# A change to a kernel

A Trainium2 kernel in raw Bass. Each change is traced through the code before it is run; then its result is given, and at the end why.

## The inputs

From the reference program:

~~~python
D_MODEL = 1024
BATCH = 1
SEQ = 256
DEPTH = 1
FOX_HEADS = 8
FOX_HEAD_DIM = 128
FOX_WIDTH = FOX_HEADS * FOX_HEAD_DIM
FOX_BLOCK = 128
GDN_HEADS = 8
GDN_HEAD_K = 128
GDN_HEAD_V = 128
GDN_K_WIDTH = GDN_HEADS * GDN_HEAD_K
GDN_V_WIDTH = GDN_HEADS * GDN_HEAD_V
GDN_CONV = 4
GDN_CONV_CH = 2 * GDN_K_WIDTH + GDN_V_WIDTH
GDN_CHUNK = 64
D_FF = 2816
FFN_CONV = 3
EPS = 1e-6
IN_SIZES = (FOX_WIDTH, FOX_WIDTH, FOX_WIDTH, FOX_HEADS,
            GDN_K_WIDTH, GDN_K_WIDTH, GDN_V_WIDTH, GDN_HEADS, GDN_HEADS, GDN_V_WIDTH,
            D_MODEL, D_MODEL)
D_IN = sum(IN_SIZES)
GRID_W = 64
NA_WIDTH = D_MODEL // 2
NA_HEADS = 8
NA_HEAD_DIM = NA_WIDTH // NA_HEADS
WIN_ROWS_MAX = 8
WIN_COLS = 16
POOL_WIDTH = D_MODEL - NA_WIDTH
POOL_WINDOWS = (2, 4, 8, 16)
POOL_GROUPS = len(POOL_WINDOWS)
POOL_GROUP_DIM = POOL_WIDTH // POOL_GROUPS
MIX_WIDTH = NA_WIDTH + POOL_WIDTH
IN_WIDTH = 3 * NA_WIDTH + POOL_WIDTH
D_FF_2 = -(-8 * D_MODEL // (3 * 256)) * 256
def setup_inputs(seed=0):
    out = dict(first_inputs(seed))
    for name, value in second_inputs(seed + 1).items():
        if name != "x":
            out[name + "_2"] = value
    return out
def setup_inputs(seed=0):
    import zlib
    import numpy as np
    out = dict(_drawn_inputs(seed))
    spreads = {}
    factors = {'gdn_norm': 2.929,
     'norm1_g_2': 4.546,
     'q_norm_g_2': 8.0,
     'k_norm_g_2': 8.0,
     'rpb_2': 19.992,
     'pool_scale_2': 5.232,
     'norm2_g_2': 12.524}
    for name, (base, spread) in spreads.items():
        noise = np.random.default_rng([zlib.crc32(name.encode()), seed]).standard_normal(out[name].shape)
        drawn = base * np.exp(spread * noise) if base else spread * noise
        out[name] = __import__('jax').numpy.asarray(drawn.astype(out[name].dtype))
    for name, factor in factors.items():
        out[name] = (out[name] * factor).astype(out[name].dtype)
    return out
~~~

## The kernel

This version passes the check below. Parts that the changes do not touch are left out, as marked.

~~~python
from contextlib import ExitStack
import numpy as np
import concourse.bass as bass
from concourse import mybir
F32 = mybir.dt.float32
F32R = mybir.dt.float32r
ALU = mybir.AluOpType
ACT = mybir.ActivationFunctionType
AX = mybir.AxisListType
P = 128
T = 256
TT = T // P
D = 1024
KD = D // P
HEADS = 8
DH = 128
UNITS = HEADS * TT
FF = 2816
KF = FF // P
# ... lines 20 to 26 stand in the diff
GRID_ROWS = T // GRID
WIN_COLS = 16
RPB_ROWS, RPB_COLS = 15, 31
NA_DIM = 64
NA_W = HEADS * NA_DIM
POOL_WINDOWS = (2, 4, 8, 16)
POOL_REACH = max(POOL_WINDOWS) // 2
BLOCK = 16
NBLK = P // BLOCK
SIZES = (D, D, D, HEADS, D, D, D, HEADS, HEADS, D, D, D)
C_FQ, C_FK, C_FV, C_FF, C_GQ, C_GK, C_GV, C_GA, C_GB, C_GZ, C_GF, C_GG = (sum(SIZES[:i]) for i in range(12))
# ... lines 38 to 42 left out
for _name, _n in (("norm_mix", KD), ("norm_ffn", KD), ("norm1", KD), ("norm2", KD), ("norm_final", KD), ("gconv", 24 * 4),
                  ("fconv", 2 * KF * 3), ("gdn_norm", 1), ("pool_scale", 4), ("qg", 1), ("kg", 1),
# ... lines 45 to 50 left out
for _name, _n in (("ident", P), ("upper", P), ("ones", 4), ("causal", P), ("decay_mask", P),
# ... lines 52 to 59 left out
DOWN_ORDER = [(k, c) for k in range(0, KF - 6, HALF) for c in range(2)] + [(k, c) for c in range(2) for k in (16, 20)]
def panels():
    out = []
    def add(product, x, fm, w, k0, kt, c0):
        out.append((product, x, "fm" if fm else "tm", w, k0, kt, c0, PW))
    def add_wide(product, x, w, k0, kt, c0, apart=PW):
        out.append((product, x, "wide", w, k0, kt, c0, apart))
    for k in (0, HALF):
        for j in range(2):
            add(("k", j), "mix", True, "w_in", k, HALF, C_GK + j * PW)
    for i, (kind, j) in enumerate(CONV_ORDER):
        c0 = {"k": C_GK, "q": C_GQ, "v": C_GV, "z": C_GZ}[kind]
        if kind == "z":
            add_wide((kind, j), "mix", "w_in", HALF * CONV_ORDER[:i].count((kind, j)), HALF, c0 + j * WIDE)
        else:
            add((kind, j), "mix", True, "w_in", 0, KD, c0 + j * PW)
    for j in range(2):
        for k in (0, HALF):
            add_wide(("fv", j), "mix", "w_in", k, HALF, C_FV + j * WIDE)
    for j in range(4):
        for kind, c0 in (("fq", C_FQ), ("fk", C_FK)):
            add((kind, j), "mix", True, "w_in", 0, KD, c0 + j * PW)
    for kind, x, w, c0 in (("gate_f", "mix", "w_in", C_GF), ("gate_g", "mix", "w_in", C_GG),
                           ("branch_f", "yf", "w_branch_fox", 0), ("branch_g", "yg", "w_branch_gdn", 0)):
        for j in range(4):
            add((kind, j), x, True, w, 0, KD, c0 + j * PW)
# ... lines 86 to 111 left out
PLAN = panels()
HALVES = [(i, k, min(n, p[5] - k)) for i, p in enumerate(PLAN) for n in (2 if p[2] == "wide" else HALF,)
# ... lines 114 to 151 left out
def build(nc, a, out, scratch_a, scratch_x, scratch_c):
    ctx = ExitStack()
    with ctx:
        def sem(name):
            return ctx.enter_context(nc.semaphore(name))
# ... lines 157 to 160 left out
        xhi, xlo = x_halves[:, 0], x_halves[:, 1]
        raw = [at(f"panel_raw{i}", [P, KD * PW], 3 + i) for i in range(3)]
        whi = [at(f"panel_hi{i}", [P, HALF * PW], 6 + i / 2, F32R) for i in range(4)]
        wlo = [at(f"panel_lo{i}", [P, HALF * PW], 8 + i / 2, F32R) for i in range(4)]
# ... lines 165 to 232 left out
        st = small("stats", [P, 176])
# ... lines 234 to 249 left out
        def PR(name):
            lo, hi = PARAMS[name]
            return prm[:, lo:hi]
        ident, upper, ones = C("ident"), C("upper"), C("ones")[:, 0:1].broadcast_to([P, P])
# ... lines 254 to 256 left out
        rsq, half_rsq = st[:, 120:124], st[:, 124:126]
# ... lines 258 to 267 left out
        beta_u = st[:, 16:32]
        gc_u = st[:, 32:48]
        egc_u = st[:, 48:64]
        kdec_s = st[:, 64:72]
        s_u, inv_rk = st[:, 72:88], st[:, 160:176]
        ss_k, ss_q = st[:, 88:104], st[:, 104:120]
        nst = st[:, 48:48 + 32].rearrange("p (h c) -> p h c", c=4)
        def col2(i):
            return slice(i * PW, (i + 1) * PW)
        def wide(i):
            return slice(i * WIDE, (i + 1) * WIDE)
        def four_units(b):
            return slice(4 * b, 4 * b + 4)
        def fox_stats(hh):
            return st[:, 128 + 4 * hh:130 + 4 * hh], st[:, 130 + 4 * hh:132 + 4 * hh]
# ... lines 283 to 301 left out
        def qk_sums(j):
            return st[:, 16 * (1 + j):16 * (2 + j)]
        def fconv(s, j, c, back):
            w = PARAMS["fconv"][0] + (s * KF + 2 * j + c) * 3 + 2 - back
            return prm[:, w:w + 1]
        def gconv(p, c, back):
            w = PARAMS["gconv"][0] + (8 * KINDS[p[0]] + 2 * p[1] + c) * 4 + 3 - back
            return prm[:, w:w + 1]
        TOK = {"k": tok_k, "v": tok_v}
        def conv_rows(c):
            kind, j = CONVS[c]
            return (kT if kind == "k" else qT)[:, four_units(j), :].rearrange("p (f t) d -> p f (t d)", t=2)
        s_x = [[sem(f"x_landed{m}_{c}") for c in range(2)] for m in range(TT)]
# ... lines 315 to 320 stand in the diff
        s_minus_half, s_zeros = sem("minus_half_set"), sem("zeros_set")
        s_sq_act, s_sq_dve = sem("row_squares_by_act"), sem("row_squares_by_dve")
        s_gained = [sem(f"gained_h{c}") for c in range(2)]
        s_msum, s_mean, s_rms, s_rms2 = sem("square_sums"), sem("square_means"), sem("row_rms"), sem("row_rms_products")
        s_prm = sem("params_scaled")
        s_h_act, s_h_dve = sem("h_scaled_by_act"), sem("h_scaled_by_dve")
        s_xhi = sem("x_hi_turned")
# ... lines 328 to 367 left out
        rings = {"few": [0, 1], "fox": [2, 3], "side": [4, 5, 6, 7], "gemm": [0, 1, 2, 3]}
# ... lines 369 to 375 left out
        def bank_of(key):
            return banks[place[key][0]]
        def room(key):
            n, use = place[key]
            return [(s_emptied[n], use)] if use else []
        def filled(key):
            return s_filled[place[key][0]], fill[key]
        def empties(key):
            return s_emptied[place[key][0]]
        def emptied(key):
            n, use = place[key]
            return s_emptied[n], use + 1
        def will_fill(key):
            n = place[key][0]
            times[n] += 1
            fill[key] = times[n]
            return s_filled[n]
# ... lines 393 to 400 left out
        def side(key):
            return bank_for("side", key)
# ... lines 403 to 406 left out
        weights = {"w_in": a["w_in"][0], "w_branch_fox": a["w_branch_fox"][0], "w_branch_gdn": a["w_branch_gdn"][0],
# ... lines 408 to 410 left out
        def w_rows(w, k0, kt, c0, n):
            return w[k0 * P:(k0 + kt) * P, c0:c0 + n].rearrange("(k p) c -> p k c", p=P)
        def panel_view(flat, how, k0, kt):
            n = WIDE if how == "wide" else PW
            return flat[:, k0 * n:(k0 + kt) * n].rearrange("p (k c) -> p k c", c=n)
        def raw_view(i, k0, kt):
            return panel_view(raw[i % 3], PLAN[i][2], k0 + (HALF if i == 3 else 0), kt)
        def raw_landed(i):
            return (s_raw_4th, 16) if i == 3 else (s_raw[i % 3], LANDED[i])
# ... lines 420 to 422 left out
        X_OF = {"mix": (xhi, xlo), "ffn": (xhi, xlo), "norm1": (xhi, xlo), "norm2": (xhi, xlo), "yf": (yfh, yfl),
                "yg": (ygh, ygl), "y": (yh, yl), "act": (acth, actl), "act2": (acth, actl), "na": (mixh, mixl),
                "pooled": (mixh, mixl)}
        def x_ready(x, kx):
            j = kx // 2
            if x in ("mix", "ffn", "norm1", "norm2"):
# ... lines 429 to 445 left out
        def tensor_program(e):
            def mm(o, l, r, start=True, stop=True):
                return e.matmul(o, l, r, start=start, stop=stop, skip_group_check=True)
            waited = set()
            def gemm(n):
                i, k0, kt = HALVES[n - 1]
                key, x, how, _, kp, _, _, _ = PLAN[i]
                first, last = n - 1 == FIRST_HALF[key], n == END[key]
                two = how in ("wide", "hl")
                targets = [(*key, 0), (*key, 1)] if two else [key]
                if first:
                    for target in targets:
# ... lines 458 to 474 stand in the diff
                            mm(o, hi[:, k, js], x_halves[:, :, kx, :], begin and k == 0, False)
                            i_ = mm(o[:, 0:T], lo[:, k, js], xh[:, kx, :], False, last and k == kt - 1)
                            continue
                        for m, (xx, ww) in enumerate(((xh, hi), (xl, hi), (xh, lo))):
                            l, r = (ww[:, k, js], xx[:, kx, :]) if how == "fm" else (xx[:, kx, js], ww[:, k, :])
                            i_ = mm(o, l, r, begin and k == 0 and m == 0, last and k == kt - 1 and m == 2)
                    if two and last and j == 0:
                        i_.then_inc(will_fill(targets[0]), 1)
                i_.then_inc(s_half, 1)
            def turn_x(x, j):
                key = ("turn", x, j)
                b3 = pairs(side(key))
                for s, v in room(key):
                    e.wait_ge(s, v)
                for k in range(2):
                    for m in range(TT):
                        f = 2 * j + k
                        i_ = e.transpose(b3[:, k, m * P:(m + 1) * P], h[:, m, f * P:(f + 1) * P], ident)
                i_.then_inc(will_fill(key), 1)
            def row_factor(x, order):
                key = ("row", x)
                bank = side(key)
                for s, v in room(key):
                    e.wait_ge(s, v)
                e.wait_ge(s_rms, order)
                for m in range(TT):
                    i_ = e.transpose(bank[:, m * P:(m + 1) * P], rsq[:, m:m + 1].broadcast_to([P, P]), ident)
                i_.then_inc(will_fill(key), 1)
            def conv_turn(c):
                key = ("conv_turn", c)
                b4 = units(side(key))
                src = conv_rows(c) if CONVS[c][0] == "k" else conv_tmp[SEQ.index(CONVS[c]) % 4]
                for s, v in room(key):
                    e.wait_ge(s, v)
                e.wait_ge(s_gated, c + 1)
                for f in range(2):
                    for t in range(TT):
                        i_ = e.transpose(b4[:, 2 * f + t, :], src[:, f, t * P:(t + 1) * P], ident)
                i_.then_inc(will_fill(key), 1)
            def q_sums(c):
                key = ("q_sums", c)
                bank = side(key)
                for s, v in room(key):
# ... lines 518 to 526 left out
                i_.then_inc(will_fill(key), 1)
            def gates_pe(stage):
                key = ("gates", stage)
                bank = side(key)
                for s, v in room(key):
                    e.wait_ge(s, v)
                if stage == 0:
                    e.wait_ge(s_sm_lo, 1)
                    for k in range(KD):
                        for m, (xx, ww) in enumerate(((xhi, wsmh), (xlo, wsmh), (xhi, wsml))):
                            i_ = mm(bank[0:SMALL, 0:T], ww[:, k, :], xx[:, k, :], k == 0 and m == 0,
                                    k == KD - 1 and m == 2)
                if stage == 1:
                    e.wait_ge(*emptied(("gates", 0)))
                    for m in range(TT):
                        i_ = e.transpose(bank[:, m * SMALL:(m + 1) * SMALL], gateT[:, m * P:(m + 1) * P],
                                         ident[0:SMALL, 0:SMALL])
# ... lines 544 to 550 left out
                if stage == 3:
                    for b0, c0 in ((0, 0), (256, 8)):
                        mm(bank[0:8, b0:b0 + 128], lg0[:, c0:c0 + 8], upper)
# ... lines 554 to 556 left out
                i_.then_inc(will_fill(key), 1)
            def turn_units(name, src, b):
# ... lines 559 to 564 left out
                i_.then_inc(will_fill(key), 1)
            def products_kk(name, rhs, b):
# ... lines 567 to 572 left out
                i_.then_inc(will_fill(key), 1)
            def px_16(b):
# ... lines 575 to 583 left out
                i_.then_inc(will_fill(key), 1)
            def xp_16(b):
# ... lines 586 to 594 left out
                i_.then_inc(will_fill(key), 1)
            def x_turn(b):
# ... lines 597 to 605 left out
                i_.then_inc(will_fill(key), 1)
            def px_32(b):
# ... lines 608 to 616 left out
                i_.then_inc(will_fill(key), 1)
            def xp_32(b):
# ... lines 619 to 627 left out
                i_.then_inc(will_fill(key), 1)
            def px_64(b):
# ... lines 630 to 637 left out
                i_.then_inc(will_fill(key), 1)
            def xp_64(b):
# ... lines 640 to 647 left out
                i_.then_inc(will_fill(key), 1)
            def x_turn2(b):
# ... lines 650 to 656 left out
                i_.then_inc(will_fill(key), 1)
            def four(name, b, terms):
# ... lines 659 to 666 left out
                i_.then_inc(will_fill(key), 1)
# ... lines 668 to 698 left out
            def fox_scores(hh):
# ... lines 700 to 706 left out
                mm(bank[:, P:3 * P], qfT[:, hh, P:T], kfT[:, hh, :]).then_inc(will_fill(key), 1)
            def fox_turn(hh):
# ... lines 709 to 715 left out
                i_.then_inc(will_fill(key), 1)
            def fox_values(hh):
# ... lines 718 to 727 left out
                mm(bank[:, P:T], vf[:, 1, vs], pT[:, 2 * P:3 * P], False, True).then_inc(will_fill(key), 1)
            def qk_turn(j, s_):
# ... lines 730 to 737 left out
                i_.then_inc(will_fill(key), 1)
            def na_scores(pair):
                heads = (2 * pair, 2 * pair + 1)
                for hh in heads:
                    side(("na_s", hh))
                    for s, v in room(("na_s", hh)):
# ... lines 744 to 746 left out
                for m in range(TT):
                    for p0, hh in zip((0, NA_DIM), heads):
                        i_ = mm(pairs(bank_of(("na_s", hh)))[:, m, :],
                                q2T[p0:p0 + NA_DIM, pair, m * P:(m + 1) * P], k2T[p0:p0 + NA_DIM, pair, :])
                        if m == TT - 1:
                            i_.then_inc(will_fill(("na_s", hh)), 1)
            def na_turn(hh):
                key = ("na_t", hh)
                c3 = pairs(side(key))
                for s, v in room(key):
                    e.wait_ge(s, v)
                e.wait_ge(s_na_norm, hh + 1)
                for k in range(2):
                    for m in range(TT):
                        i_ = e.transpose(c3[:, k, m * P:(m + 1) * P], na_p[hh % 4][:, m, k * P:(k + 1) * P], ident)
                i_.then_inc(will_fill(key), 1)
            def na_values(pair):
                key = ("na_y", pair)
                bank = side(key)
                for s, v in room(key):
# ... lines 767 to 771 left out
                for k in range(2):
                    for p0, hh in ((0, 2 * pair), (NA_DIM, 2 * pair + 1)):
                        i_ = mm(bank[p0:p0 + NA_DIM, 0:T], v2[:, k, hh * NA_DIM:(hh + 1) * NA_DIM],
                                na_pT[hh % 4][:, k, :], k == 0, k == 1)
                i_.then_inc(will_fill(key), 1)
            def pool_mean(g):
                key = ("pool_m", g)
                bank = side(key)
                for s, v in room(key):
# ... lines 781 to 787 left out
                i_.then_inc(will_fill(key), 1)
            def pool_out(g):
                key = ("pool_y", g)
                bank = side(key)
                for s, v in room(key):
                    e.wait_ge(s, v)
                e.wait_ge(*emptied(("pool_m", g)))
                e.wait_ge(s_wpool, 16)
                mm(bank[:, 0:T], wpool[:, g, :], poolT[:, g, :]).then_inc(will_fill(key), 1)
            e.wait_ge(s_zeros, 1)
            for _ in range(WARM_UP):
                mm(banks[0], zeros[:, 0:P], zeros)
            e.wait_ge(s_ident, 16)
            for j in range(2):
                e.wait_ge(s_h_dve, 2 * j + 2)
                turn_x("mix", j)
            for n in range(1, STEPS + 1):
                gemm(n)
                if n == 1:
                    for j in range(2, 4):
                        e.wait_ge(s_h_act, j - 1)
                        e.wait_ge(s_h_dve, j + 3)
                        turn_x("mix", j)
                if n in (15, 17, 25, 27):
                    gates_pe((15, 17, 25, 27).index(n))
# ... lines 813 to 858 left out
                for x, kind in (("ffn", "out"), ("norm1", "down"), ("norm2", "out2")):
                    for c in range(2):
                        if n == END[kind, c] + 1:
                            for m in range(TT):
                                e.wait_ge(*emptied((kind, c, m)))
                            for j in (2 * c, 2 * c + 1):
                                turn_x(x, j)
                if n == END["out", 1] + 3:
                    row_factor("ffn", 2)
                if n == END["out2", 1] + 3:
                    row_factor("norm2", 5)
# ... lines 870 to 883 left out
        def scalar_program(e):
            def copy(o, i_, scale=1.0):
                return e.activation(o, i_, ACT.Copy, scale=scale)
            def split(n):
                if n > STEPS:
                    return
                i, k0, kt = HALVES[n - 1]
                e.wait_ge(*raw_landed(i))
                if n > 4:
                    e.wait_ge(s_half, n - 4)
                how = PLAN[i][2]
                copy(panel_view(whi[(n - 1) % 4], how, 0, kt), raw_view(i, k0, kt)).then_inc(s_hi, 1)
            def row_squares(sums, src, order):
                if order > 1:
                    e.wait_ge(s_sq_act, order - 1)
                e.activation(norm_junk[0][:, 0:src.shape[-1]], src[:, 0, :], ACT.Square,
                             accum_out=sums).then_inc(s_sq_act, 1)
            def turn_x(x, j, gain):
                b3 = pairs(bank_of(("turn", x, j)))
                e.wait_ge(*filled(("turn", x, j)))
# ... lines 904 to 909 stand in the diff
                copy(norm_row, bank_of(("row", x))[:, 0:T]).then_inc(empties(("row", x)), 1)
            def tmp_free(m):
                if m >= 4:
                    p = SEQ[m - 4]
                    if p[0] == "z":
                        e.wait_ge(*emptied(p))
                    elif p[0] == "v":
# ... lines 917 to 919 left out
            def conv_copy(c):
# ... lines 921 to 924 left out
                copy(conv_tmp[SEQ.index(p) % 4], b3)
                if c >= 4:
                    e.wait_ge(s_gated, c - 3)
                for f in range(2):
                    i_ = copy(conv_acc[c % 4][:, f, :], b3[:, f, :], gconv(p, f, 0))
# ... lines 930 to 933 left out
            def conv_out(c):
# ... lines 935 to 937 left out
                if kind == "k":
                    copy(tok_k[:, four_units(j), :], bank).then_inc(empties(("conv_turn", c)), 1)
                else:
                    e.wait_ge(s_k_scale, 1)
                    for u in range(4):
                        i_ = copy(tok_v[:, 4 * j + u, :], bank[:, u, :], inv_rk[:, 4 * j + u:4 * j + u + 1])
# ... lines 944 to 965 left out
            def zero(o):
                return copy(o, ident[:, 0:o.shape[2]].unsqueeze(1).broadcast_to(o.shape), 0.0)
            def scaled_keys(dst, tile, scales, heads, s_done):
                for hh in heads:
                    copy(dst[:, hh, :], tok_k[:, 2 * hh + tile, :], scales[hh]).then_inc(s_done, 1)
# ... lines 971 to 977 left out
            def turned(name, dst, b):
                e.wait_ge(*filled((name, b)))
                copy(dst[:, four_units(b), :], units(bank_of((name, b)))).then_inc(empties((name, b)), 1)
            def px_16():
                e.wait_ge(*filled(("px", 0, 1)))
                copy(of_pairs(PX[0], 0)[:, units_8(1)], of_16(bank_of(("px", 0, 1)))).then_inc(empties(("px", 0, 1)), 1)
# ... lines 984 to 1000 left out
            def four(name, b, dst, scale=1.0):
                e.wait_ge(*filled((name, b)))
                copy(dst, units(bank_of((name, b))), scale).then_inc(empties((name, b)), 1)
# ... lines 1004 to 1016 left out
            def fox_turned(hh):
# ... lines 1018 to 1020 left out
                copy(fox_pT[hh % 2], bank_of(("fox_t", hh))[:, 0:3 * P]).then_inc(empties(("fox_t", hh)), 1)
            def fox_hi(hh):
                e.wait_ge(*filled(("fox_y", hh)))
                copy(yfh[:, hh, :], bank_of(("fox_y", hh))[:, 0:T]).then_inc(s_yf_hi, 1)
            def fox_project(kind, j):
                e.wait_ge(*product((kind, j)))
                dst, scale = (qfT, float(DH) ** -0.5) if kind == "fq" else (kfT, 1.0)
                copy(dst[:, 2 * j:2 * j + 2, :], pairs(bank_of((kind, j))), scale).then_inc(empties((kind, j)), 1)
# ... lines 1029 to 1032 left out
            def mix_hi(j):
                e.wait_ge(s_mixed, j + 1)
                copy(yh[:, 2 * j:2 * j + 2, :], gate_g[:, 2 * j:2 * j + 2, :]).then_inc(s_y_hi, 1)
# ... lines 1036 to 1047 left out
            def ffn_hi(j):
                e.wait_ge(s_f_mul, j + 1)
                copy(acth[:, 2 * j:2 * j + 2, :], ff_tanh[j % 4]).then_inc(s_f_hi, 1)
            def by_token(kind, j):
                dst = {"qk2": qk2[:, j].rearrange("p t s c -> p t (s c)"), "u2": u2, "v2": v2}[kind]
                e.wait_ge(s_rms2, 3)
                for m in range(TT):
                    e.wait_ge(*product_of((kind, j), m))
                    copy(dst[:, m, :], bank_of((kind, j, m)), rsq[:, 2 + m:3 + m]).then_inc(empties((kind, j, m)), 1)
# ... lines 1057 to 1062 left out
            def qk_turned(j, s_):
# ... lines 1064 to 1066 left out
                dst, gain = (k2T, "kg") if s_ else (q2T, "qg")
                copy(dst[:, 2 * j:2 * j + 2, :], pairs(bank_of(("qk_turn", j, s_))), PR(gain)) \
# ... lines 1069 to 1076 left out
            def na_turned(hh):
# ... lines 1078 to 1080 left out
                copy(na_pT[hh % 4], pairs(bank_of(("na_t", hh)))).then_inc(empties(("na_t", hh)), 1)
            def na_hi(pair):
                e.wait_ge(*filled(("na_y", pair)))
                copy(mixh[:, pair, :], bank_of(("na_y", pair))[:, 0:T]).then_inc(s_na_hi, 1)
            def pool_hi(g):
                e.wait_ge(*filled(("pool_y", g)))
                copy(mixh[:, 4 + g, :], bank_of(("pool_y", g))[:, 0:T], PR("pool_scale")[:, g:g + 1]) \
                    .then_inc(s_pool_hi, 1)
            def ffn2_low(s, j):
                if j >= 2:
                    e.wait_ge(s_g_mul, j - 1)
                for m in range(2):
                    e.wait_ge(*product_of(("up2", s, j), m))
                    copy(ff_acc[j % 2][s][:, m, :], bank_of(("up2", s, j, m))[:, T:2 * T]).then_inc(s_g_low, 1)
# ... lines 1095 to 1099 left out
            def ffn2_hi(j):
                e.wait_ge(s_g_mul, j + 1)
                copy(acth[:, 2 * j:2 * j + 2, :], f2_tanh[j % 4]).then_inc(s_g_hi, 1)
            x_rows = a["x"][0].rearrange("(t p) d -> p t d", p=P)
            for c in range(2):
                e.dma_start(h[:, 1, wide(c)], x_rows[:, 1, wide(c)]).then_inc(s_x[1][c], 16)
            e.dma_start(prm, a["params"]).then_inc(s_params, 16)
# ... lines 1107 to 1114 stand in the diff
            e.wait_ge(s_rms, 1)
            for j in range(2, 4):
                copy(h[:, 0, col2(j)], h[:, 0, col2(j)], rsq[:, 0:1]).then_inc(s_h_act, 1)
# ... lines 1118 to 1123 stand in the diff
                    e.wait_ge(s_small_f, 16)
                    e.wait_ge(s_small_ab, 16)
                    copy(wsmh, wsm).then_inc(s_sm_hi, 1)
                if n == 19:
                    e.wait_ge(s_gv, GV_ABS)
# ... lines 1129 to 1131 left out
                    e.activation(coef[:, 8:16], PR("a_log"), ACT.Exp).then_inc(s_ga, 1)
# ... lines 1133 to 1203 left out
                if n == 76:
                    for b in range(4):
                        e.wait_ge(*filled(("yg", b)))
                        copy(ygh[:, 2 * b:2 * b + 2, :].rearrange("p h (t q) -> p (h t) q", t=2),
                             units(bank_of(("yg", b))), PR("gdn_norm")).then_inc(s_yg_hi, 1)
# ... lines 1209 to 1231 left out
                for x, kind, gain, first in (("ffn", "out", "norm_ffn", 2), ("norm1", "down", "norm1", 4),
                                             ("norm2", "out2", "norm2", 8)):
                    for c in range(2):
# ... lines 1235 to 1243 left out
                        if n == END[kind, c]:
                            e.wait_ge(*emptied((kind, c, 0)))
                            row_squares(row_sums[:, 0, 0, c:c + 1], h[:, :, wide(c)],
                                        first + (2 * c if x == "norm1" else c) + 1)
                if n == END["out", 1] + 3:
                    row_factor("ffn")
                if n == END["out2", 1] + 3:
                    row_factor("norm2")
                if n - 3 in TAIL_AT and TAIL_AT[n - 3] != KF // 2 - 2:
# ... lines 1253 to 1257 left out
                if n == END["up", 1, KF // 2 - 1]:
                    ffn_hi(KF // 2 - 2)
# ... lines 1260 to 1284 left out
        def vector_program(e):
            def split(n):
                if n > STEPS:
                    return
                i, k0, kt = HALVES[n - 1]
                w = (n - 1) % 4
                e.wait_ge(s_hi, n)
                hi, lo = (panel_view(x[w], PLAN[i][2], 0, kt) for x in (whi, wlo))
                e.tensor_tensor(lo, raw_view(i, k0, kt), hi.bitcast(F32),
                                ALU.subtract).then_inc(s_lo, 1)
            def row_squares(sums, src, order):
                if order > 1:
                    e.wait_ge(s_sq_dve, order - 1)
                e.tensor_tensor_reduce(norm_junk[1][:, 0:src.shape[-1]], src[:, 1, :], src[:, 1, :], 1.0, 0.0, ALU.mult,
                                       ALU.add, sums).then_inc(s_sq_dve, 1)
            def row_means(dst, sums, order, squares_done):
                e.wait_ge(s_sq_act, squares_done)
                e.wait_ge(s_sq_dve, squares_done)
                e.tensor_reduce(dst, sums, AX.X, ALU.add).then_inc(s_msum, 1)
                e.wait_ge(s_msum, order)
# ... lines 1305 to 1315 stand in the diff
                acc, tmp = conv_acc[c % 4], conv_tmp[SEQ.index(p) % 4]
                for back in backs:
                    for f in range(2):
                        if back == 1:
                            e.wait_ge(*emptied(p))
                        else:
                            e.wait_ge(s_taps, 6 * c + 2 * (back - 2) + f + 1)
                        e.scalar_tensor_tensor(acc[:, f, back:], tmp[:, f, 0:T - back], gconv(p, f, back),
# ... lines 1324 to 1345 left out
            def decay(b):
                for u in range(4 * b, 4 * b + 4):
                    i_ = e.scalar_tensor_tensor(decayT[:, u, :], gc_row[:, u, :], gc_u[:, u:u + 1], C("decay_mask"),
                                                ALU.subtract, ALU.add)
                i_.then_inc(s_dec_sub, 1)
            def z_silu(j):
                for m in range(TT):
                    e.wait_ge(s_gz_tanh, 2 * j + m + 1)
                    tanh = conv_tmp[SEQ.index(("z", j, m)) % 4].rearrange("p c t -> p (c t)")
                    e.scalar_tensor_tensor(gz[:, m, wide(j)], tanh, 1.0, bank_of(("z", j, m)), ALU.add, ALU.mult) \
                        .then_inc(empties(("z", j, m)), 1)
            def gates_1():
# ... lines 1358 to 1360 left out
                gate_bias = PR("gate_bias").unsqueeze(1).broadcast_to([P, 2, 16])
# ... lines 1362 to 1403 left out
            def gates_sums():
# ... lines 1405 to 1408 left out
                e.tensor_tensor(kdec_s, cum[:, 16:24], cum[:, 0:8], ALU.subtract).then_inc(s_gv, 1)
# ... lines 1410 to 1472 left out
            def xp_64():
                first, second = BLOCKS_64
                for b in range(2):
                    dst = XT[first, units_8(b), second]
                    e.wait_ge(*filled(("xp", 2, b)))
                    e.tensor_tensor(dst, dst, bank_of(("xp", 2, b))[first].rearrange("p (u w) -> p u w", u=8),
                                    ALU.subtract).then_inc(empties(("xp", 2, b)), 1)
# ... lines 1480 to 1486 left out
            def fox_bias(hh):
                nm, _ = fox_stats(hh)
# ... lines 1489 to 1497 left out
            def fox_normalise(hh):
                _, sums = fox_stats(hh)
# ... lines 1500 to 1506 left out
            def fox_lo(hh):
                e.wait_ge(s_yf_hi, hh + 1)
                e.tensor_tensor(yfl[:, hh, :], bank_of(("fox_y", hh))[:, 0:T], yfh[:, hh, :].bitcast(F32),
                                ALU.subtract).then_inc(empties(("fox_y", hh)), 1)
# ... lines 1511 to 1515 left out
            def mix_lo(j):
                e.wait_ge(s_y_hi, j + 1)
                e.tensor_tensor(yl[:, 2 * j:2 * j + 2, :], gate_g[:, 2 * j:2 * j + 2, :],
                                yh[:, 2 * j:2 * j + 2, :].bitcast(F32), ALU.subtract).then_inc(s_y, 1)
# ... lines 1520 to 1535 left out
            def add_scaled_to_h(c):
                for m in range(TT):
                    e.wait_ge(*product_of(("down2", c), m))
                    e.scalar_tensor_tensor(h[:, m, wide(c)], bank_of(("down2", c, m)), half_rsq[:, m:m + 1],
                                           h[:, m, wide(c)], ALU.mult, ALU.add).then_inc(empties(("down2", c, m)), 1)
# ... lines 1541 to 1562 left out
            def ffn_lo(j):
                e.wait_ge(s_f_hi, j + 1)
                e.tensor_tensor(actl[:, 2 * j:2 * j + 2, :], ff_tanh[j % 4], acth[:, 2 * j:2 * j + 2, :].bitcast(F32),
                                ALU.subtract).then_inc(s_f_lo, 1)
# ... lines 1567 to 1570 left out
            def qk_means(j):
                e.wait_ge(s_n_sq, j + 1)
                e.tensor_reduce(qk_sums(j).rearrange("p (t h) -> p t h", t=2), sq2.rearrange(
                    "p t s (h d) -> p t (s h) d", d=NA_DIM), AX.X, ALU.add).then_inc(s_n_ss, 1)
                e.wait_ge(s_n_ss, j + 1)
                e.tensor_scalar(qk_sums(j), qk_sums(j), 1.0 / NA_DIM, EPS, ALU.mult, ALU.add).then_inc(s_n_ms, 1)
            def qk_normalise(j):
                s4 = qk2[:, j].rearrange("p t s (h d) -> p (t s h) d", d=NA_DIM)
                e.wait_ge(s_n_rs, j + 1)
                e.tensor_tensor(s4, s4, qk_sums(j).unsqueeze(2).broadcast_to([P, 16, NA_DIM]), ALU.mult) \
# ... lines 1581 to 1600 left out
            def na_lo(pair):
                e.wait_ge(s_na_hi, pair + 1)
                e.tensor_tensor(mixl[:, pair, :], bank_of(("na_y", pair))[:, 0:T],
                                mixh[:, pair, :].bitcast(F32), ALU.subtract).then_inc(empties(("na_y", pair)), 1)
# ... lines 1605 to 1607 left out
            def pool_lo(g):
                e.wait_ge(s_pool_hi, g + 1)
                e.scalar_tensor_tensor(mixl[:, 4 + g, :], bank_of(("pool_y", g))[:, 0:T], PR("pool_scale")[:, g:g + 1],
                                       mixh[:, 4 + g, :].bitcast(F32), ALU.mult, ALU.subtract) \
                    .then_inc(empties(("pool_y", g)), 1)
            def ffn2_scaled(s, j):
# ... lines 1614 to 1617 left out
                if s == 0:
                    if j == 0:
                        e.wait_ge(*emptied(("row", "norm2")))
# ... lines 1621 to 1627 left out
            def ffn2_lo(j):
                e.wait_ge(s_g_hi, j + 1)
                e.tensor_tensor(actl[:, 2 * j:2 * j + 2, :], f2_tanh[j % 4], acth[:, 2 * j:2 * j + 2, :].bitcast(F32),
                                ALU.subtract).then_inc(s_g_lo, 1)
            e.memset(zeros, 0.0).then_inc(s_zeros, 1)
            for c in range(2):
# ... lines 1634 to 1645 stand in the diff
                e.wait_ge(s_sq_act, c + 1)
            for j in range(2):
# ... lines 1648 to 1654 stand in the diff
            for j in range(2, 4):
                e.tensor_scalar(h[:, 1, col2(j)], h[:, 1, col2(j)], rsq[:, 1:2], None, ALU.mult).then_inc(s_h_dve, 1)
# ... lines 1657 to 1662 stand in the diff
                    e.wait_ge(s_sm_hi, 1)
                    e.tensor_tensor(wsml, wsm, wsmh.bitcast(F32), ALU.subtract).then_inc(s_sm_lo, 1)
                if n == 15:
                    e.wait_ge(*filled(("gates", 0)))
                    e.tensor_copy(gateT, bank_of(("gates", 0))[0:SMALL, 0:T]).then_inc(empties(("gates", 0)), 1)
# ... lines 1668 to 1770 left out
                if n == 65:
                    for m, s in enumerate(UNIT_HALVES):
                        e.wait_ge(s_osq, m + 1)
                        e.tensor_reduce(st[:, s], o_squares[:, s, :], AX.X, ALU.add).then_inc(s_oss, 1)
                if n == 66:
                    e.wait_ge(s_oss, 2)
                    e.wait_ge(s_q_eps, 1)
                    e.scalar_tensor_tensor(st[:, 0:16], st[:, 0:16], 1.0 / DH, ss_q, ALU.mult, ALU.add) \
                        .then_inc(s_o_ms, 1)
                if n == 73:
                    e.wait_ge(s_o_rs, 1)
                    e.wait_ge(s_ogz, 2)
                    for s in UNIT_HALVES:
                        e.tensor_tensor(o_tok[:, s, :], o_tok[:, s, :], per_unit(st[:, s], 8), ALU.mult) \
                            .then_inc(s_on, 1)
                if n == 76:
                    for b in range(4):
# ... lines 1788 to 1790 left out
                        e.scalar_tensor_tensor(lo, units(bank_of(("yg", b))), PR("gdn_norm"), hi.bitcast(F32), ALU.mult,
                                               ALU.subtract).then_inc(empties(("yg", b)), 1)
# ... lines 1793 to 1798 left out
                for j in range(4):
                    if j < 2 and n == END["fv", j]:
                        for m in range(TT):
                            e.wait_ge(*product_of(("fv", j), m))
                            e.tensor_copy(vf[:, m, wide(j)], bank_of(("fv", j, m))).then_inc(empties(("fv", j, m)), 1)
                    if n == min(END["branch_g", j] + 1, END["branch_g", 3]) and j < 3:
                        mix_lo(j)
                    if n == END["branch_f", j]:
                        branch("branch_f", j, gate_f, s_gate_f)
                    if n == END["branch_g", j]:
                        branch("branch_g", j, gate_g, s_gate_g)
                if n == END["branch_g", 3]:
                    mix_lo(3)
                for x, kind, gain, first in (("ffn", "out", "norm_ffn", 2), ("norm1", "down", "norm1", 4),
                                             ("norm2", "out2", "norm2", 8)):
                    turn0 = {"ffn": 4, "norm1": 8, "norm2": 12}[x]
                    if n == END[kind, 0] and x == "ffn":
                        e.wait_ge(s_h_in, 16)
                    for c in range(2):
                        if n == END[kind, c] + 1:
                            if x == "norm1" and c == 0:
                                e.wait_ge(s_gained[0], 1)
                                row_squares(row_sums[:, 1, 1, c:c + 1], norm_gain[c], first + 2 * c + 2)
                            for j in (2 * c, 2 * c + 1):
                                turn_x(x, j, PR(gain), turn0 + j + 1)
                            if x == "norm1" and c == 1:
# ... lines 1825 to 1827 left out
                        if n == END[kind, c]:
                            if x == "norm2":
# ... lines 1830 to 1833 left out
                            row_squares(row_sums[:, 0, 1, c:c + 1], h[:, :, wide(c)],
                                        first + (2 * c if x == "norm1" else c) + 1)
                    if n == END[kind, 1] + 1:
                        S = 2 if x == "norm1" else 1
                        row_means(rsq[:, 0:2 * S].rearrange("p (s m) -> p s m", s=S), row_sums[:, 0:S],
                                  *{"ffn": (2, 4), "norm1": (3, 8), "norm2": (4, 10)}[x])
                        if x == "norm1":
# ... lines 1841 to 1849 left out
                if n - 3 in TAIL_AT and TAIL_AT[n - 3] != KF // 2 - 2:
# ... lines 1851 to 1855 left out
                for s, j in UP_AT.get(n, ()):
                    if j == 0 and s == 0:
                        e.wait_ge(*emptied(("row", "ffn")))
                    ffn_scaled(s, j)
                if n == END["up", 1, KF // 2 - 1]:
                    ffn_lo(KF // 2 - 2)
# ... lines 1862 to 1894 left out
        def pool_program(e):
# ... lines 1896 to 1928 left out
            for n in range(1, STEPS + 1):
# ... lines 1930 to 1935 left out
                if n == 66:
                    e.wait_ge(s_o_ms, 1)
                    power(st[:, 0:16], 16).then_inc(s_o_rs, 1)
# ... lines 1939 to 1977 left out
        def sync_program(e):
            def fetch(i):
                if i >= len(PLAN):
                    return
                _, _, how, w, k0, kt, c0, apart = PLAN[i]
                if i > 3:
                    e.wait_ge(s_lo, LAST_HALF[i - 3] + 1)
                dst = raw_view(i, 0, kt)
                parts = 2 if apart != PW else 1
                n = dst.shape[-1] // parts
                for s in range(parts):
# ... lines 1989 to 1998 stand in the diff
                    fetch(i + 3)
            for n in range(1, STEPS + 1):
                for i in range(len(PLAN)):
                    if LAST_HALF[i] + 1 == n + 3:
                        fetch(i + 3)
                if n == 3:
                    e.dma_start(wsm[:, :, 0:HEADS], w_rows(weights["w_in"], 0, KD, C_FF, HEADS)).then_inc(s_small_f, 16)
                    e.dma_start(wsm[:, :, HEADS:SMALL], w_rows(weights["w_in"], 0, KD, C_GA, 2 * HEADS)) \
# ... lines 2007 to 2026 left out
                if n == 48:
# ... lines 2028 to 2033 left out
                    for m, mat in enumerate((X, XT)):
                        e.wait_ge(s_blk_back[m], 16)
                        for b in range(NBLK):
                            c0 = (b if m else b % 4) * BLOCK
                            e.dma_start(mat[b * BLOCK:(b + 1) * BLOCK, :, c0:c0 + BLOCK],
                                        scratch_x[m, b].rearrange("u s t -> s u t")).then_inc(s_inv_in[m], 16)
                if n == END["branch_g", 3]:
                    e.wait_ge(s_ogz, 2)
                    e.dma_start(h, x_rows).then_inc(s_h_in, 16)
# ... lines 2043 to 2051 left out
                if n == END["up", 1, KF // 2 - 1]:
                    norm_final = a["norm_final"]
                    e.dma_start(gain_final, bass.AP(tensor=norm_final.tensor, offset=norm_final.offset,
                                                    ap=[[0, P], [1, D]])).then_inc(s_gain, 16)
            out_rows = out[0].rearrange("(t p) d -> p t d", p=P)
            for c in range(2):
                for m in range(TT):
                    e.wait_ge(*emptied(("down2", c, m)))
                    e.dma_start(out_rows[:, m, wide(c)], h[:, m, wide(c)]).then_inc(s_out, 16)
# ... lines 2061 to 2101 left out
    for name, v in (("norm_mix", tiles(g("norm_mix")[0])), ("norm_ffn", tiles(g("norm_ffn")[0])),
                    ("norm1", tiles(g("norm1_g_2")[0])), ("norm2", tiles(g("norm2_g_2")[0])),
                    ("norm_final", tiles(g("norm_final"))),
                    ("gconv", g("gdn_conv_w")[0].reshape(4, 24, P).transpose(2, 1, 0).reshape(P, 96)),
                    ("fconv", g("ffn_conv_w")[0].reshape(3, 2 * KF, P).transpose(2, 1, 0).reshape(P, 2 * KF * 3)),
                    ("gdn_norm", g("gdn_norm").T), ("pool_scale", tiles(g("pool_scale_2")[0])),
                    ("qg", np.tile(g("q_norm_g_2")[0], 2)[:, None]), ("kg", np.tile(g("k_norm_g_2")[0], 2)[:, None]),
# ... lines 2109 to 2117 left out
    feed.update(rpb_skew=np.ascontiguousarray(skew), params=params, constants=_constants(), bands=_bands())
# ... lines 2119 to 2128 left out
~~~

## The check

Each version is built for the chip and then run in the instruction-level simulator with its race detector on. The run must end, and the outputs must be finite and agree with the reference within bounds. A version can fail by a data race, a semaphore race, a deadlock, NaN or inf, wrong values, a read of memory that it has not written, or a refusal by the build. The simulator fills memory that was never written with NaN and refuses most reads of bytes that still belong to an earlier tile.

## Change 1, to the kernel above

~~~diff
--- before.py
+++ after.py
@@ -20,7 +20,7 @@
 PW = 256
 WIDE = 2 * PW
 HALF = 4
-WARM_UP = 4
+WARM_UP = 5
 EPS = 1e-6
 NEG = -1e30
 GRID = 64
@@ -315,6 +315,8 @@
         s_ident, s_consts, s_params = sem("identity_landed"), sem("constants_landed"), sem("params_landed")
         s_small_f, s_small_ab = sem("small_f_landed"), sem("small_ab_landed")
         s_raw, s_raw_4th = [sem(f"panel_landed{i}") for i in range(3)], sem("fourth_panel_landed")
+        s_raw_1st, s_hi_1st, s_lo_1st = sem("first_part_landed"), sem("first_part_hi_split"), sem("first_part_lo_split")
+        s_xhi_1st, s_xlo_1st = sem("first_x_hi_turned"), sem("first_x_lo_turned")
         s_hi, s_lo, s_half = sem("half_hi_split"), sem("half_lo_split"), sem("half_multiplied")
         s_filled = [sem(f"bank_filled{i}") for i in range(8)]
         s_emptied = [sem(f"bank_emptied{i}") for i in range(8)]
@@ -458,17 +460,22 @@
                         bank_for(ring_of(key), target)
                 xh, xl = X_OF[x]
                 hi, lo = (panel_view(w[(n - 1) % 4], how, 0, kt) for w in (whi, wlo))
-                e.wait_ge(s_lo, n)
-                for j in range(2):
+                for j, ks, landed in [(j, ks, landed) for ks, landed in
+                                      (((range(2), (s_lo_1st, 1)), (range(2, HALF), (s_lo, 1))) if n == 1 else
+                                       ((range(kt), (s_lo, n)),)) for j in range(2)]:
+                    if j == 0:
+                        e.wait_ge(*landed)
                     js = slice(j * P, (j + 1) * P)
                     if first and j < len(targets):
                         for s, v in room(targets[j]):
                             e.wait_ge(s, v)
                     o = bank_of(targets[j]) if two else bank_of(key)[:, j * 256:(j + 1) * 256]
                     begin = first and (two or j == 0)
-                    for k in range(kt):
+                    for k in ks:
                         kx = kp + k0 + k
-                        if (x, kx // 2) not in waited:
+                        if n == 1 and kx == 0:
+                            e.wait_ge(s_xlo_1st, 1)
+                        elif (x, kx // 2) not in waited:
                             waited.add((x, kx // 2))
                             e.wait_ge(*x_ready(x, kx))
                         if how == "hl":
@@ -904,6 +911,8 @@
                 for k in range(2):
                     f = 2 * j + k
                     i_ = copy(xhi[:, f, :], b3[:, k, :], gain[:, f:f + 1])
+                    if x == "mix" and f == 0:
+                        i_.then_inc(s_xhi_1st, 1)
                 i_.then_inc(s_xhi, 1)
             def row_factor(x):
                 e.wait_ge(*filled(("row", x)))
@@ -1107,8 +1116,11 @@
             for c in range(2):
                 e.wait_ge(s_x[0][c], 16)
                 row_squares(x_sums[:, 0, c:c + 1], h[:, :, wide(c)], c + 1)
-            split(1)
-            e.wait_ge(s_prm, 1)
+            e.wait_ge(s_raw_1st, 16)
+            copy(panel_view(whi[0], "fm", 0, 2), raw_view(0, 0, 2)).then_inc(s_hi_1st, 1)
+            e.wait_ge(*raw_landed(0))
+            copy(panel_view(whi[0], "fm", 2, 2), raw_view(0, 2, 2)).then_inc(s_hi, 1)
+            e.wait_ge(s_params, 16)
             for j in range(2):
                 turn_x("mix", j, PR("norm_mix"))
             split(2)
@@ -1118,6 +1130,7 @@
             split(3)
             for j in range(2, 4):
                 turn_x("mix", j, PR("norm_mix"))
+            e.wait_ge(s_prm, 1)
             for n in range(1, STEPS + 1):
                 split(n + 3)
                 if n == 13:
@@ -1305,11 +1318,16 @@
                 e.tensor_scalar(rsq[:, 0:2], rsq[:, 0:2], 1.0 / D, EPS, ALU.mult, ALU.add).then_inc(s_mean, 1)
             def turn_x(x, j, gain, order):
                 b3 = pairs(bank_of(("turn", x, j)))
-                e.wait_ge(s_xhi, order)
                 for k in range(2):
                     f = 2 * j + k
+                    if order == 1 and k == 0:
+                        e.wait_ge(s_xhi_1st, 1)
+                    else:
+                        e.wait_ge(s_xhi, order)
                     i_ = e.scalar_tensor_tensor(xlo[:, f, :], b3[:, k, :], gain[:, f:f + 1], xhi[:, f, :].bitcast(F32),
                                                 ALU.mult, ALU.subtract)
+                    if order == 1 and k == 0:
+                        i_.then_inc(s_xlo_1st, 1)
                 i_.then_inc(empties(("turn", x, j)), 1)
             def conv_taps(c, backs):
                 p = CONVS[c]
@@ -1634,12 +1652,9 @@
                 e.wait_ge(s_x[1][c], 16)
                 row_squares(x_sums[:, 1, c:c + 1], h[:, :, wide(c)], c + 1)
             row_means(rsq[:, 0:2], x_sums, 1, 2)
-            e.wait_ge(s_params, 16)
-            e.tensor_scalar(PR("gconv"), PR("gconv"), 0.5, None, ALU.mult)
-            e.tensor_scalar(PR("fconv")[:, 0:KF * 3], PR("fconv")[:, 0:KF * 3], 0.5, None, ALU.mult)
-            e.tensor_scalar(PR("gdn_norm"), PR("gdn_norm"), 0.5, None, ALU.mult)
-            e.tensor_tensor(PR("norm1"), PR("norm1"), PR("norm_final"), ALU.mult)
-            e.tensor_scalar(PR("qg"), PR("qg"), float(NA_DIM) ** -0.5, None, ALU.mult).then_inc(s_prm, 1)
+            e.wait_ge(s_hi_1st, 1)
+            e.tensor_tensor(panel_view(wlo[0], "fm", 0, 2), raw_view(0, 0, 2),
+                            panel_view(whi[0], "fm", 0, 2).bitcast(F32), ALU.subtract).then_inc(s_lo_1st, 1)
             e.wait_ge(s_rms, 1)
             for c in range(2):
                 e.wait_ge(s_x[0][c], 16)
@@ -1648,7 +1663,10 @@
                 for m in range(TT):
                     e.tensor_scalar(h[:, m, col2(j)], h[:, m, col2(j)], rsq[:, m:m + 1], None, ALU.mult) \
                         .then_inc(s_h_dve, 1)
-            split(1)
+            e.wait_ge(s_hi, 1)
+            e.tensor_tensor(panel_view(wlo[0], "fm", 2, 2), raw_view(0, 2, 2),
+                            panel_view(whi[0], "fm", 2, 2).bitcast(F32), ALU.subtract).then_inc(s_lo, 1)
+            e.wait_ge(s_params, 16)
             for j in range(2):
                 turn_x("mix", j, PR("norm_mix"), j + 1)
             split(2)
@@ -1657,6 +1675,11 @@
             split(3)
             for j in range(2, 4):
                 turn_x("mix", j, PR("norm_mix"), j + 1)
+            e.tensor_scalar(PR("gconv"), PR("gconv"), 0.5, None, ALU.mult)
+            e.tensor_scalar(PR("fconv")[:, 0:KF * 3], PR("fconv")[:, 0:KF * 3], 0.5, None, ALU.mult)
+            e.tensor_scalar(PR("gdn_norm"), PR("gdn_norm"), 0.5, None, ALU.mult)
+            e.tensor_tensor(PR("norm1"), PR("norm1"), PR("norm_final"), ALU.mult)
+            e.tensor_scalar(PR("qg"), PR("qg"), float(NA_DIM) ** -0.5, None, ALU.mult).then_inc(s_prm, 1)
             for n in range(1, STEPS + 1):
                 split(n + 3)
                 if n == 13:
@@ -1989,10 +2012,13 @@
                     e.dma_start(dst[:, :, s * n:(s + 1) * n], w_rows(weights[w], k0, kt, c0 + s * apart, n)) \
                         .then_inc(raw_landed(i)[0], 16)
             x_rows = a["x"][0].rearrange("(t p) d -> p t d", p=P)
-            for c in range(2):
-                e.dma_start(h[:, 0, wide(c)], x_rows[:, 0, wide(c)]).then_inc(s_x[0][c], 16)
+            e.dma_start(h[:, 0, wide(0)], x_rows[:, 0, wide(0)]).then_inc(s_x[0][0], 16)
             e.dma_start(cst[:, 0:P], a["constants"][:, 0:P]).then_inc(s_ident, 16)
-            for i in range(3):
+            e.dma_start(h[:, 0, wide(1)], x_rows[:, 0, wide(1)]).then_inc(s_x[0][1], 16)
+            _, _, _, w, k0, _, c0, _ = PLAN[0]
+            e.dma_start(raw_view(0, 0, 2), w_rows(weights[w], k0, 2, c0, PW)).then_inc(s_raw_1st, 16)
+            e.dma_start(raw_view(0, 2, 2), w_rows(weights[w], k0 + 2, 2, c0, PW)).then_inc(raw_landed(0)[0], 16)
+            for i in (1, 2):
                 fetch(i)
             for i in range(3):
                 if LAST_HALF[i] + 1 <= 3:
~~~

### Trace

1. The hunks in order.
- `WARM_UP` goes from 4 to 5: one more matmul of `zeros` into `banks[0]`.
- Five new semaphores: `s_raw_1st`, `s_hi_1st`, `s_lo_1st`, `s_xhi_1st`, `s_xlo_1st`.
- `gemm`: for n == 1 the k loop is cut into `range(2)` and `range(2, HALF)`, each run over j = 0, 1. It waits on `s_lo_1st`, `s_lo` and `s_xlo_1st`.
- Scalar `turn_x`: the copy of f = 0 for "mix" increments `s_xhi_1st`.
- Scalar start: `split(1)` becomes two copies into `whi[0]`. The wait on `s_prm` becomes one on `s_params`, and `s_prm` is awaited before the main loop.
- Vector `turn_x`: for order 1 and k = 0 the wait is on `s_xhi_1st`, and `s_xlo_1st` is incremented.
- Vector start: the scalings of `prm` move behind the fourth `turn_x`; `split(1)` becomes two subtractions into `wlo[0]`.
- Sync: the x and identity loads are reordered, and panel 0 comes in two DMAs.

2. DMA of panel 0. `PLAN[0]` is `(("k", 0), "mix", "fm", "w_in", 0, 4, C_GK, 256)`. The first DMA fills `raw_view(0, 0, 2)`, columns 0 to 511 of `raw[0]`, from row blocks 0 and 1. The second fills columns 512 to 1023 from blocks `k0 + 2` and `k0 + 3`. Does `LANDED[0]` still match? An "fm" panel has `parts = 1`, so `fetch(0)` gave 16, and the second DMA gives 16 on `raw_landed(0)[0]`. The first has its own semaphore, so no increment of one can fill the wait of the other, which is the Trainium skill's warning on its DMA page. `fetch(3)` writes `raw[0]` from `k0 + HALF`, columns 1024 on for k0 = 0, clear of both. Matched.

3. x and identity. `s_x[0][0]`, `s_ident` and `s_x[0][1]` each keep one DMA of 16.

4. Scalar split. `e.wait_ge(s_raw_1st, 16)` precedes the copy of blocks 0 and 1; `e.wait_ge(*raw_landed(0))` precedes that of blocks 2 and 3. `s_hi` rises once, so `split(2)` still makes it 2 and vector's `e.wait_ge(s_hi, n)` keeps its numbers. `whi[0]` had no earlier user at n = 1 in the printed lines.

5. Vector split. `s_hi_1st` covers the raw and hi operands of the first part, because scalar waited for the DMA. `s_hi >= 1` covers the second. `s_lo` rises once, after both subtractions in vector's FIFO. Could the earlier write of `wlo[0]` meet junk of the squares if the memory is shared? `row_means` has waited for both `s_sq_act >= 2` and `s_sq_dve >= 2`, so squares by either engine are complete whatever the layout. Both operands are SBUF tensors, fp32 viewed, from partition 0.

6. Can the new waits close a cycle? Vector stops at `s_hi_1st`; scalar reaches that copy after its own squares and a DMA, needing nothing from vector. Vector then waits for `s_rms`, fed by `row_means`, which is already issued. It increments `s_h_dve`; tensor at `2 * j + 2` turns the pairs; scalar, having met only `s_params`, fills xhi. Scalar's `s_prm` wait stands after its four `turn_x` calls. Vector reaches the scalings after its four, which need scalar's xhi, splits 2 and 3 and tensor's turns. Those turns for j = 2, 3 follow `gemm(1)`, which needs `s_lo_1st`, `s_lo >= 1` and x pairs 0 and 1, all earlier. No cycle. Whether pool waits for `s_prm` stands in lines left out.

7. `gemm(1)` by hand. `first` is true, `last` false, `two` false, targets `[("k", 0)]`. The trips are (j 0, k 0 1), (j 1, k 0 1), (j 0, k 2 3), (j 1, k 2 3). `start` is true only for j 0, k 0, m 0. It clears the bits of the whole bank, and j 1 then overwrites columns 256 to 511 where the bits are clear. On the second pass k is 2, so nothing is cleared again, and both halves accumulate. Is a term lost or doubled? Four k by three m by two j remain 24 matmuls, and `s_half` rises once after the last.

8. Waits in `gemm(1)`. At kx 0 it is `s_xlo_1st >= 1`. Vector increments that after `xlo[:, 0, :]`, having waited for `s_xhi_1st`, so xhi and xlo of block 0 exist. At kx 1, `("mix", 0)` is not yet in `waited`, so the full `x_ready` is awaited. In the j 1 trip, kx 0 waits again harmlessly. For kx 2, pair 1 is awaited. In `gemm(2)`, kx 0 finds `("mix", 0)` in `waited`, truly met. For k 2 and 3 the j == 0 trip waits for `s_lo >= 1` before either j.
For n above 1 the list has one range with `(s_lo, n)`, and the j 0 wait equals the former one.

9. `turn_x`, j = 0. Scalar's copy of f 0 reads `b3[:, 0, :]` and increments `s_xhi_1st`; scalar then reads `b3[:, 1, :]`. Vector reads `b3[:, 0, :]` once that semaphore is 1. Are these overlapping? The xhi bytes are not: vector reads block 0 and scalar writes block 1. `pairs` of one side bank gives both k in one 2 KiB bank, so two reads by different engines on one bank and quadrant are unordered. The Trainium skill's PSUM page calls this a collision on the chip even for reads, and warns of wrong data. As a data race on bytes it is none: both accesses only read, and the columns are disjoint. No printed line settles whether the check counts read against read, so this stays the one open risk.
No write enters that bank meanwhile: its refill waits for `empties(("turn", x, j))`, incremented after vector's k 1, which itself waits for `s_xhi >= 1`, scalar's last read.

10. Late scalings of `prm`. Who reads scaled columns early? The four `turn_x` calls read `norm_mix` only, and neither it nor `gate_bias` or `a_log` is scaled. Scalar uses of `gconv` stand in the main loop, behind `s_prm`. Vector's own later `conv_taps` reads `gconv` it wrote itself, and the Trainium skill says FIFO alone does not make that safe. The chain is: scalar passes `s_prm`, then `split(4)` increments `s_hi` to 4, and vector's `split(4)` waits for 4 before any tap. The scalings touch disjoint columns, and `norm_final` is only read. Both engines now wait for `s_params >= 16` before `norm_mix`. Any reads of it by pool would stand in omitted lines; nothing printed shows one before the scalings.

11. Warm-up. The fifth matmul writes `banks[0]` on tensor, ahead of the first `gemm` on that same in-order engine, and `start=True` later clears the bits. No other engine reads the bank earlier in the printed lines.

12. Weighing. Counts, flags, values and semaphore pairings all close. The riskiest new access is vector's early read of the turn bank beside scalar's second read: its data are ordered by `e.wait_ge(s_xhi_1st, 1)`, and reuse of the bank by `e.wait_ge(s_xhi, order)` for k 1. It would fail only if the check reports two reads of one PSUM bank as a conflict. Hidden pool uses of `s_prm` are a lesser doubt. The forecast is a pass, with that bank conflict as the main alternative.

Verdict before the run: it passes the check (chance of passing: 66 in 100).

### Result

The version failed with a data race.

~~~text
PsumBankConflict: PSUM bank conflict (core 0): DVE READ(bank4) and the earlier Activation READ(bank4) both use PSUM bank 4, partitions 0-31, and nothing orders them: the earlier instruction is Activation instruction #9 and engine DVE is only synchronized with Activation instructions through #8.
Prior Instruction I-6199 : ACT Activation out=[dt.float32r@x_halves_49_set+256:[[4096, 128], [1, 256]]] in=[dt.float32@bank4_set+256:[[512, 128], [1, 256]], 0, dt.float32@params_148_set+1:[[299, 128], [1, 1]], 0] func=ActivationFunctionType.Copy  update:S[x_hi_turned]++1
Current Instruction I-7833 : DVE TensorScalarPtr wait:S[first_x_hi_turned]>=1 out=[dt.float32r@x_halves_49_set+2048:[[4096, 128], [1, 256]]] in=[dt.float32@bank4_set:[[512, 128], [1, 256]], dt.float32@params_148_set:[[299, 128], [1, 1]], dt.float32@x_halves_49_set:[[4096, 128], [1, 256]]] op0=AluOpType.mult reverse0=False op1=AluOpType.subtract reverse1=False apply_transpose=False is_tensor_scalar_addr=False is_scalar_tensor_tensor=True is_tensor_tensor_scan=False negate_second_output=False  update:S[first_x_lo_turned]++1
~~~

## Trying a fix

Step 9 found it: I-7833 is vector's k 0 read of bank4, released by `s_xhi_1st`; I-6199 (Activation #9) is scalar's f 1 read at `+256`. Ordering scalar's second copy after `s_xlo_1st` separates them and keeps the early first low half.

~~~diff
--- before.py
+++ after.py
@@ -914,4 +914,5 @@
                     if x == "mix" and f == 0:
                         i_.then_inc(s_xhi_1st, 1)
+                        e.wait_ge(s_xlo_1st, 1)
                 i_.then_inc(s_xhi, 1)
             def row_factor(x):
~~~

Scalar's f 1 read now follows vector's k 0 read, and vector's k 1 read already follows scalar through `s_xhi`, so bank4 has one reader at a time. Vector's first subtraction needs only `s_xhi_1st`, `s_params` and work scalar has already issued, so no cycle closes. No semaphore count changes. What remains is a fault hidden behind this one, most likely a reader of the late-scaled `prm` in left-out lines. Chance of passing: 85 in 100.

The patched version passed the check.

The run confirms that ordering the two bank reads is enough for the check; the patched version was not run on a chip. The forecast's feared reader of the late-scaled `prm` in left-out lines was a guess, and no such fault showed. The patch cures the fault and keeps the early first low half. It gives up overlapping scalar's second copy with vector's first subtraction. Waiting on `s_xhi` at vector's k 0 would also mend it, losing that early start.

## Why change 1 failed

By the PSUM page that step 9 cites, accesses by two engines need an order per bank and 32-partition quadrant, read against read included. Before the change, `e.wait_ge(s_xhi, order)` ahead of vector's loop put both of scalar's reads first.

The fault is real on a chip whenever the reads overlap: in that page's runs, whose accesses were made to overlap, `PSUM_COLLISION` came on 20 of 20 executes, and colliding readers mostly got wrong data. This kernel on a chip: not run.

The trace in hindsight. Step 9 found the exact pair, cited the page and kept the pair as "the one open risk". Its sentences that the bytes give no data race, and that the printed lines do not settle whether the check counts read against read, were true. The check's list does not name a PSUM bank conflict; the result reports it as a data race.

Step 9 applied the `s_xhi` wait to the refill of the bank and to k 1, but did not ask what had protected k 0 before the change.

Step 12 went wrong in its forecast of a pass: `e.wait_ge(s_xhi_1st, 1)` orders the xhi data, but not the bank, and the page that step 9 cited goes by bank and quadrant. It did keep the bank conflict as the main alternative. The patched version passed, so the doubts about left-out readers of `prm` and waits on `s_prm` did not come true in the check. Step 7's 24 matmuls and the semaphore counts stand on recount.

To carry over. When a semaphore is moved to an earlier instruction so that another engine starts sooner, list every later access by the first engine to the same PSUM bank and quadrant. Reads of disjoint columns count, and each needs an order against the newcomer.
